# A change to a kernel

A Trainium2 kernel in Tile. Each change is traced through the code before it is run; then its result is given, and at the end why.

## The inputs

From the reference program:

~~~python
D_MODEL = 1024
BATCH = 1
SEQ = 512
DEPTH = 2
PLE_DIM = 256
R_HEADS = 4
R_DK = 64
R_DV = 128
R_CHUNK = 128
ROPE_BASE = 10000.0
M_HEADS = 4
M_DK = 64
M_DV = 128
M_CHUNK = 64
M_CONV = 4
AB_MIX = R_HEADS * R_DV + M_HEADS * M_DV
AB_SIZES = (R_HEADS * R_DK, R_HEADS * R_DK, R_HEADS * R_DV, R_HEADS * R_DV,
            M_HEADS * M_DK, M_HEADS * M_DK, M_HEADS * M_DV, M_HEADS * M_DV,
            M_HEADS, M_HEADS)
AB_COLS = sum(AB_SIZES)
N_HEADS = 16
N_KV_GROUPS = 2
HEAD_DIM = 64
CMP_BLOCK = 32
CMP_STRIDE = 16
CMP_HIDDEN = 256
SLC_BLOCK = 64
N_SELECT = 16
WINDOW = 512
Q_BLOCK = 128
NSA_SIZES = (N_HEADS * HEAD_DIM,) + (N_KV_GROUPS * HEAD_DIM,) * 6 + (N_HEADS * 3,)
NSA_COLS = sum(NSA_SIZES)
D_FF = 2816
FFN_CONV = 3
NEG = -1e30
BIG = 1e30
EPS = 1e-6
kernel_name = 'hybrid_retnet_mlstm_nsa_convffn'
~~~

The reference program's inputs, by name, type and shape:

~~~text
x: float32 [1, 512, 1024]
p: float32 [2, 1, 512, 256]
ab_norm_g: float32 [1, 1024]
ab_w_in: float32 [1, 1024, 3080]
ab_conv_w: float32 [1, 4, 512]
ab_conv_b: float32 [1, 512]
ab_ret_norm_g: float32 [1, 512]
ab_ig_b: float32 [1, 4]
ab_fg_b: float32 [1, 4]
ab_m_norm_g: float32 [1, 512]
ab_w_out: float32 [1, 1024, 1024]
nsa_norm_g: float32 [1, 1024]
nsa_w_in: float32 [1, 1024, 1840]
nsa_q_norm_g: float32 [1, 64]
nsa_k_norm_g: float32 [1, 3, 64]
nsa_cmp_pos_k: float32 [1, 32, 64]
nsa_cmp_pos_v: float32 [1, 32, 64]
nsa_cmp_w1k: float32 [1, 2048, 256]
nsa_cmp_w2k: float32 [1, 256, 64]
nsa_cmp_w1v: float32 [1, 2048, 256]
nsa_cmp_w2v: float32 [1, 256, 64]
nsa_gate_b: float32 [1, 48]
nsa_w_out: float32 [1, 1024, 1024]
ffn_norm_g: float32 [2, 1024]
ffn_w_up: float32 [2, 1024, 5632]
ffn_conv_w: float32 [2, 3, 2816]
ffn_conv_b: float32 [2, 2816]
ffn_w_down: float32 [2, 2816, 1024]
ple_w: float32 [2, 256, 1024]
ple_norm_g: float32 [2, 1024]
ple_gate_norm_g: float32 [2, 1024]
ple_w_gate: float32 [2, 1024, 1024]
~~~

## The kernel

This version passes the check below. Parts that the changes do not touch are left out, as marked.

~~~python
from collections import defaultdict
from contextlib import ExitStack, contextmanager
import numpy as np
import concourse.bass as bass
import concourse.tile as tile
from concourse import mybir
from concourse._compat import with_exitstack
from concourse.masks import make_identity
F32 = mybir.dt.float32
F32R = mybir.dt.float32r
BF16 = mybir.dt.bfloat16
I32 = mybir.dt.int32
AF = mybir.ActivationFunctionType
ALU = mybir.AluOpType
AX = mybir.AxisListType.X
PSUM = bass.MemoryType.PSUM
P = 128
T = 512
NTT = T // P
D = 1024
KD = D // P
FF = 2816
NF = FF // P
PARTS = ((0, 8), (8, 16), (16, 22))
EPS = 1e-6
NEG = -1e30
OFF = (0, 512, 1024, 896)
# ... lines 28 to 35 stand in the diff
C_AB, C_NSA, C_FFN, C_PLE, C_PLG = 0, 8, 16, 32, 48
C_FCW = 64
C_FCB = C_FCW + 2 * 3 * NF
C_ACW = C_FCB + 2 * NF
C_ACB = C_ACW + 4 * 4
C_IG = C_ACB + 4
C_FG = C_IG + 1
C_NGB = C_FG + 1
C_POS = C_NGB + 1
C_ABG = C_POS + 64
# ... lines 46 to 49 left out
class Trunk:
    def __init__(self, ctx, tc, ins, out):
        self.tc, self.nc, self.I, self.out = tc, tc.nc, ins, out
# ... lines 53 to 57 left out
        self.const = ctx.enter_context(tc.tile_pool(name="const", bufs=1))
        self.wp = ctx.enter_context(tc.tile_pool(name="wp", bufs=3))
        self.yp = ctx.enter_context(tc.tile_pool(name="yp", bufs=28))
        self.scp = ctx.enter_context(tc.tile_pool(name="scp", bufs=6))
        self.tiny = ctx.enter_context(tc.tile_pool(name="tiny", bufs=4))
        self.pp = ctx.enter_context(tc.tile_pool(name="pp", bufs=2, space=PSUM))
        self.ones = self.const.tile([P, P], F32, name="ones")
        nc.gpsimd.memset(self.ones, 1.0)
        self.cols0 = self.const.tile([P, KD], F32, name="cols0")
        self.cols = self.const.tile([P, NCOL], F32, name="cols")
        self.hp = ctx.enter_context(tc.tile_pool(name="hp", bufs=1))
        self.dram = ctx.enter_context(tc.tile_pool(name="dram", bufs=1, space=bass.MemoryType.DRAM))
        self.ep = ctx.enter_context(tc.tile_pool(name="ep", bufs=1))
        self.h = [None] * KD
        self.ident = self.const.tile([P, P], F32, name="ident")
        make_identity(nc, self.ident)
        nc.scalar.activation(self.small(1), self.ones[:, 0:1], AF.Copy)
    def behind(self, *engines):
        traced = self.nc.cur_bb.bb.instructions
        stack = ExitStack()
        for e in engines:
            stack.enter_context(self.tc.issue_after(next(i for i in reversed(traced) if i.engine == e.engine)))
        return stack
    @contextmanager
    def in_source_order(self, *engines):
        traced = self.nc.cur_bb.bb.instructions
        last = traced[-1]
        yield
        begin = next(k for k in reversed(range(len(traced))) if traced[k] is last) + 1
        kinds = [e.engine for e in engines]
        ahead = {}
        for i in traced[begin:]:
# ... lines 90 to 93 left out
    def pair(self, k, dtype):
        return self.hp.tile([P, 2, T], dtype, name=self.nm("hp"), tag=f"hp{k}")
    def fetch(self, src, pairs=range(KD // 2)):
        for k in pairs:
            t = self.pair(k, F32)
            for b in range(2):
                m = 2 * k + b
                self.nc.sync.dma_start(t[:, b], src[m * P : (m + 1) * P])
                self.h[m] = t[:, b]
    def slot(self, k, dtype=F32):
        return self.ep.tile([P, 2, T], dtype, name=self.nm("ep"), tag=f"ep{k}")
    def nm(self, s):
        self.uid += 1
        return f"{s}_{self.uid}"
    def col(self, c, p0=0, p1=P):
        return (self.cols0 if c < KD else self.cols)[p0:p1, c : c + 1]
    def ps(self, tag):
        return self.pp.tile([P, T], F32, name=self.nm("ps"), tag=tag, bufs=BANKS[tag])
# ... lines 112 to 114 left out
    def sc(self):
        return self.scp.tile([P, T], F32, name=self.nm("sc"), tag="sc")
    def y(self):
        return self.yp.tile([P, T], F32R, name=self.nm("y"), tag="y")
    def small(self, n, p=P):
        return self.tiny.tile([p, n], F32, name=self.nm("tiny"), tag=f"t{n}")
    def split(self, hi, lo, src, eng=None):
        self.nc.scalar.activation(hi, src, AF.Copy)
        (eng or self.nc.vector).tensor_tensor(lo, src, hi.bitcast(F32), ALU.subtract)
    def load_late(self, src):
        raw = self.wp.tile([P, 1024], F32, name=self.nm("wr"), tag="wr")
        hi = self.wp.tile([P, 1024], F32R, name=self.nm("wh"), tag="wh")
        lo = self.wp.tile([P, 1024], F32R, name=self.nm("wl"), tag="wl")
        with self.tc.high_priority(offset=AHEAD):
            self.nc.sync.dma_start(raw, src)
        return (hi, lo), lambda: self.nc.scalar.activation(hi, raw, AF.Copy), lambda: self.nc.gpsimd.tensor_tensor(lo, raw, hi.bitcast(F32), ALU.subtract)
    def load(self, src, n=1024, cuts=1):
        nc = self.nc
        eng = {"v": nc.vector, "g": nc.gpsimd}[self.lo_seq[0]]
        self.lo_seq = self.lo_seq[1:] + self.lo_seq[0]
        raw = self.wp.tile([P, 1024], F32, name=self.nm("wr"), tag="wr")
        hi = self.wp.tile([P, 1024], F32R, name=self.nm("wh"), tag="wh")
        lo = self.wp.tile([P, 1024], F32R, name=self.nm("wl"), tag="wl")
        with self.tc.high_priority(offset=AHEAD):
            for c in range(cuts):
                s = slice(n // cuts * c, n // cuts * (c + 1))
                nc.sync.dma_start(raw[:, s], src[:, s])
                self.split(hi[:, s], lo[:, s], raw[:, s], eng)
        return hi, lo
    def mm3(self, out, ah, al, bh, bl, first, last):
        mm = self.nc.tensor.matmul
        mm(out, ah, bh, start=first, stop=False)
        mm(out, ah, bl, start=False, stop=False)
        mm(out, al, bh, start=False, stop=last)
    def packed(self, src):
        raw = self.wp.tile([P, 1024], F32, name=self.nm("wr"), tag="wr")
        w = self.wp.tile([P, 1024], F32R, name=self.nm("wh"), tag="wh").rearrange("p (k c m) -> p k c m", k=KD, c=2)
# ... lines 152 to 185 left out
    def acc_square(self, n, k, src):
# ... lines 187 to 190 left out
        else:
            sq = self.sc()
            nc.scalar.activation(sq, src, AF.Square)
            eng = nc.vector if k == KD - 1 else nc.gpsimd
# ... lines 195 to 201 left out
        hi, lo = self.y(), self.y()
        nc.scalar.activation(hi, self.h[k], AF.Copy, scale=g)
# ... lines 204 to 216 left out
        ps = self.ps("o")
# ... lines 218 to 230 left out
    def ws(self, src, n, w=None, cols=slice(0, T)):
        hi, lo = w or self.load(src)
        ps = self.bank()[:, cols]
# ... lines 234 to 238 left out
        def __init__(self, trunk, src, n, ts=range(NTT)):
# ... lines 240 to 258 left out
    def out_products(self, w, m, oh, ol):
        hi, lo = w
        ps = self.bank()
        for k in range(4):
            s = slice((m % 2) * 512 + k * P, (m % 2) * 512 + (k + 1) * P)
            self.mm3(ps, hi[:, s], lo[:, s], oh[k], ol[k], k == 0, k == 3)
        return ps
    def out_add(self, m, ps):
        self.nc.vector.tensor_tensor(self.h[m], self.h[m], ps, ALU.add)
    def out_proj(self, src, half, oh, ol):
        for m in range(KD):
            self.out_piece(src, half, m, oh, ol)
    def ab_mixer(self):
        nc, I, tc = self.nc, self.I, self.tc
        with ExitStack() as ctx:
# ... lines 274 to 392 left out
            def square(num):
                sq = self.sc()
# ... lines 395 to 436 left out
            def key_columns(gi):
                pt = self.ps("b")
# ... lines 439 to 498 left out
            ss = [ret_probs(b) for b in banks]
# ... lines 500 to 507 left out
            sq = [ret_out(hd, ss[hd], gs[hd]) for hd in range(2)]
# ... lines 509 to 511 left out
            ss = [ret_probs(b) for b in banks]
# ... lines 513 to 518 left out
            sq = [ret_out(2 + x, ss[x], g) for x, g in enumerate((g2, g3))]
# ... lines 520 to 543 left out
            for c in range(2):
                banks = pair_scores(mqk, c, ("a", "a", "b"))
                ss = [lstm_probs(banks[x], es[2 * c + x]) for x in range(2)]
                sums = [key_sums(es[2 * c + x]) for x in range(2)]
# ... lines 548 to 567 left out
            pt = self.ps("b")
# ... lines 569 to 588 left out
    def nsa_mixer(self):
        nc, I, tc = self.nc, self.I, self.tc
        self.keep = self.dram.tile([D, T], F32, name="keep")
        for m in (0, 1, 4, 5):
            nc.sync.dma_start(self.keep[m * P : (m + 1) * P], self.h[m])
        with ExitStack() as ctx:
            np_ = ctx.enter_context(tc.tile_pool(name="nsa", bufs=1))
# ... lines 596 to 620 left out
            def pt_tile(shape):
                return np_.tile(shape, F32R, name=self.nm("pt"), tag="pt1", bufs=4)
# ... lines 623 to 637 left out
            def gate_columns(sg):
                pt = self.ps("b")
# ... lines 640 to 643 left out
            def kv_evac(ps4):
                ss = self.small(16)
                keys = []
                for t in range(NTT):
# ... lines 648 to 654 left out
                    nc.scalar.activation(v[:, :, :, 0:64], pz[:, :, 1], AF.Copy, scale=r)
                    nc.vector.scalar_tensor_tensor(v[:, :, :, 64:128], pz[:, :, 1], r, v[:, :, :, 0:64].bitcast(F32), ALU.mult, ALU.subtract)
                    sq = self.sc()[:, 0:256].rearrange("p (b g d) -> p b g d", b=2, g=2)
                    nc.gpsimd.tensor_tensor(sq, kk, kk, ALU.mult)
                    nc.vector.tensor_reduce(ss[:, 4 * t : 4 * t + 4].rearrange("p (b g) -> p b g", b=2), sq, AX, ALU.add)
                    keys.append(kk)
                nc.vector.tensor_scalar(ss, ss, 1.0 / 64, EPS, ALU.mult, ALU.add)
                r = self.rsqrt(ss, 16)
                for t in range(NTT):
# ... lines 664 to 670 left out
            def key_stack(t, kk):
                st = np_.tile([P, 2, 2, 3, 64], F32R, name=self.nm("st"), tag="p", bufs=2)
                nc.scalar.activation(st[:, :, :, 1], kk, AF.Copy)
                nc.vector.tensor_tensor(st[:, :, :, 2], kk, st[:, :, :, 1].bitcast(F32), ALU.subtract)
                nc.gpsimd.tensor_copy(st[:, :, :, 0], st[:, :, :, 2])
                for a in range(2):
                    pk = self.ps("b")
                    for g in range(2):
                        for b in range(2):
                            src = st[:, b, g, 1 - a : 3 - a].bitcast(F32).rearrange("p a d -> p (a d)")
                            nc.tensor.transpose(pk[:, (2 * g + b) * P : (2 * g + b + 1) * P], src, self.ident)
                    for g in range(2):
                        nc.scalar.activation(kst[a][g][:, :, t * P : (t + 1) * P], pk[:, g * 256 : g * 256 + 256].rearrange("p (b s) -> p b s", b=2), AF.Copy)
            def blocks(which, hT):
                xf = np_.tile([P, 16, 64], F32, name=self.nm("xf"), tag="p", bufs=2)
                xs = [pt_tile([P, 8, 2, 64]) for _ in range(2)]
# ... lines 687 to 689 left out
                for g in range(2):
                    gs = slice(64 * g, 64 * g + 64)
                    for j2 in range(2):
                        for hf in range(2):
                            c0 = C_POS + 32 * which + 16 * j2 + 8 * hf
                            pos = self.cols[gs, c0 : c0 + 8].unsqueeze(2).to_broadcast([64, 8, 31])
                            nc.vector.tensor_tensor(xf[64 * j2 : 64 * j2 + 64, 8 * hf : 8 * hf + 8, 32 * g : 32 * g + 31], view[gs, j2, :, hf : hf + 31], pos, ALU.add)
# ... lines 697 to 699 left out
            def hidden(which, xs):
                ph = self.ps("b")
                for c in range(4):
                    hi, lo = self.load(I["w1"][which, c])
# ... lines 704 to 712 left out
                hid = self.sc()
                nc.scalar.activation(hid[0:64, 0:256], ph[64:128, 0:256], AF.Copy)
                nc.vector.tensor_tensor(hid[0:64, 0:256], hid[0:64, 0:256], ph[0:64, 0:256], ALU.add)
                nc.scalar.activation(hid[0:64, 0:256], hid[0:64, 0:256], AF.Gelu_apprx_tanh)
                return hid
            def hidden_t(hid, times):
                pt = self.ps("b")
                for q in range(2):
                    nc.tensor.transpose(pt[:, 64 * q : 64 * q + 64], hid[0:64, P * q : P * q + P], self.ident[0:64, 0:64])
                hh, hl = [self.y()[:, 0 : P * times].rearrange("p (x r b) -> p x r b", x=4, b=32) for _ in range(2)]
                self.split(hh, hl, pt[:, 0:P].rearrange("p (x b) -> p x b", x=4).unsqueeze(2).to_broadcast([P, 4, times, 32]))
                return hh, hl
            def second(which, hh, hl):
                po = self.ps("o")
                for g in range(1 + which):
                    out = po[:, 64 * g : 64 * g + 64] if which else po[0:64, 0:64]
                    for q in range(2):
                        ws = slice(P * which + 64 * q, P * which + 64 * q + 64)
                        xs = slice(2 * q + g, 2 * q + g + 2 - which)
                        ah, al = [x[:, xs].rearrange("p x r b -> p (x r b)") for x in (hh, hl)]
                        self.mm3(out, ah, al, w2[:, 0, ws], w2[:, 1, ws], q == 0, q == 1)
                return po
            def cmp_keys(po):
                kr = self.sc()
                nc.scalar.activation(kr[0:64, 0:64], po[0:64, 0:64], AF.Copy)
                nc.vector.tensor_tensor(kr[0:64, 64:128], kr[0:64, 0:64], kr[0:64, 0:64], ALU.mult)
                ss = self.small(1)
                nc.vector.tensor_reduce(ss[0:64], kr[0:64, 64:128], AX, ALU.add)
                nc.vector.tensor_scalar(ss[0:64], ss[0:64], 1.0 / 64, EPS, ALU.mult, ALU.add)
                r = self.rsqrt(ss[0:64], 1, 64)
                nc.vector.scalar_tensor_tensor(kr[0:64, 64:128], kr[0:64, 0:64], r, gains[0:64, 1], ALU.mult, ALU.mult)
                st = np_.tile([64, 3, 64], F32R, name="stc")
                nc.scalar.activation(st[:, 1], kr[0:64, 64:128], AF.Copy)
                nc.vector.tensor_tensor(st[:, 2], kr[0:64, 64:128], st[:, 1].bitcast(F32), ALU.subtract)
                nc.vector.tensor_copy(st[:, 0], st[:, 2])
                return st
            def cmp_keys_t(st):
                pk = self.ps("b")
                for a in range(2):
                    src = st[:, 1 - a : 3 - a].bitcast(F32).rearrange("p a d -> p (a d)")
                    nc.tensor.transpose(pk[:, 64 * a : 64 * a + 64], src, self.ident[0:64, 0:64])
                nc.scalar.activation(kc.rearrange("p a n -> p (a n)"), pk[:, 0:P], AF.Copy)
            def cmp_values(po):
                tmp = self.sc()
                for g in range(2):
                    hi, lo = tmp[:, P * g : P * g + 64], tmp[:, P * g + 64 : P * g + P]
                    nc.scalar.activation(hi.bitcast(F32R), po[:, 64 * g : 64 * g + 64], AF.Copy)
                    nc.vector.tensor_tensor(lo, po[:, 64 * g : 64 * g + 64], hi, ALU.subtract)
                    both = tmp[:, P * g : P * g + P].unsqueeze(1).to_broadcast([P, 4, P])
                    nc.vector.tensor_tensor(vc[g], both, rows4.unsqueeze(2).to_broadcast([P, 4, P]), ALU.mult)
            def q_copy(ps, t0):
                both = self.slot(2 + t0 // 2)
                for i in range(2):
# ... lines 766 to 776 stand in the diff
                scale = lambda: nc.vector.tensor_scalar(r, r, 0.125, None, ALU.mult)
# ... lines 778 to 791 stand in the diff
                for t in range(NTT):
                    nc.tensor.transpose(pk[:, t * P : (t + 1) * P], sts[t][hd % 8 // 4][:, hd % 4].bitcast(F32).rearrange("p a d -> p (a d)"), self.ident)
# ... lines 794 to 800 stand in the diff
                    me.c, me.tag, me.ps, me.e, me.mx, me.sm = c, tag, {}, self.sc(), self.small(16), self.small(16)
                    me.e3 = me.e.rearrange("p (r n) -> p r n", n=32)
                def products(me, jp):
                    ps = me.ps[jp] = self.ps(me.tag).rearrange("p (j h a n) -> p j h a n", j=2, h=4, a=2)
                    g = slice(32 * (me.c // 2), 32 * (me.c // 2) + 32)
                    for jj in range(2):
                        j = 2 * jp + jj
                        for q in range(4):
                            nc.tensor.matmul(ps[:, jj, q], qs[4 * me.c + q][:, j * P : (j + 1) * P], kc[:, :, g], start=True, stop=True)
                def masked(me, jp):
                    js, ps = slice(2 * jp, 2 * jp + 2), me.ps[jp]
                    e4 = me.e.rearrange("p (j h n) -> p j h n", j=4, h=4)[:, js]
                    nc.vector.tensor_tensor(e4, ps[:, :, :, 0], maskc[:, js].unsqueeze(2).to_broadcast([P, 2, 4, 32]), ALU.add)
                    nc.vector.tensor_tensor(e4, e4, ps[:, :, :, 1], ALU.add)
                def maxima(me):
                    nc.vector.tensor_reduce(me.mx, me.e3, AX, ALU.max)
                def shift(me):
                    nc.gpsimd.tensor_tensor(me.e3, me.e3, me.mx.unsqueeze(2).to_broadcast([P, 16, 32]), ALU.subtract)
                def exp(me):
                    nc.scalar.activation(me.e, me.e, AF.Exp)
                def factors(me):
                    nc.vector.tensor_reduce(me.sm, me.e3, AX, ALU.add)
                    nc.vector.reciprocal(me.sm, me.sm)
                    sm3 = me.sm.rearrange("p (j h) -> p j h", j=4)
                    nc.vector.tensor_tensor(sm3, sm3, gate[:, :, 4 * me.c : 4 * me.c + 4, 0], ALU.mult)
                def scaled(me):
                    nc.gpsimd.tensor_tensor(me.e3, me.e3, me.sm.unsqueeze(2).to_broadcast([P, 16, 32]), ALU.mult)
                def turned(me):
                    me.pt = self.ps(me.tag)
                    for j in range(NTT):
                        nc.tensor.transpose(me.pt[:, j * P : (j + 1) * P], me.e[:, j * P : (j + 1) * P], self.ident)
                def high(me):
                    pcs[me.c] = [self.y(), self.y()]
                    nc.scalar.activation(pcs[me.c][0], me.pt, AF.Copy)
                def low(me):
                    nc.vector.tensor_tensor(pcs[me.c][1], me.pt, pcs[me.c][0].bitcast(F32), ALU.subtract)
            parts, unscaled = {}, []
            def scores(hd, j, bs):
                g, nb = hd // 8, len(bs)
                w = (j + 1) * P
                qt, br = qs[hd][:, j * P : w], slice(bs[0], bs[-1] + 1)
                nmx = np_.tile([P, nb], F32, name=self.nm("nmx"), tag=f"sm{nb}", bufs=4)
                if bs[0] == 0:
                    parts[j] = [np_.tile([P, 2], F32, name=self.nm("sm"), tag="sums", bufs=4), []]
                sm, prs = parts[j]
                pr = np_.tile([P, T], F32, name=self.nm("pr"), tag="pr", bufs=6)[:, 0 : nb * w].rearrange("p (b s) -> p b s", b=nb)
# ... lines 847 to 850 left out
                nc.vector.tensor_reduce(nmx, s, AX, ALU.max, negate=True)
                for b in range(nb):
                    nc.scalar.activation(pr[:, b], s[:, b], AF.Exp, bias=nmx[:, b : b + 1], accum_out=sm[:, bs[b] : bs[b] + 1])
                    prs.append(pr[:, b])
                if bs[-1] == 1:
                    unscaled.append((sm, prs, hd, j))
                return pr
            def scale(ended):
                for sm, prs, hd, j in ended:
                    nc.vector.reciprocal(sm, sm)
                    for b in range(2):
# ... lines 862 to 882 stand in the diff
                if hd not in pos:
                    pos[hd] = self.ps("o")
                    ch, cl = pcs[hd // 4]
                    nc.tensor.matmul(pos[hd], vc[g][:, q % 4], ch, start=True, stop=False)
                    nc.tensor.matmul(pos[hd][0:64], vc[g][:, q % 4, 0:64], cl, start=False, stop=False)
                po = pos[hd]
                for b in bs:
                    for i in reversed(range(2 * c + 2)):
                        if i == 2 * c + 1:
                            at, cols = slice(7, 8) if c else slice(2, 3), slice(256 * c + P, 256 * c + 256)
# ... lines 893 to 899 stand in the diff
            def out_copy(hd):
                if hd == 15:
                    part[2] = self.sc()
                    nc.scalar.activation(part[2][0:64], pos[hd][64:128], AF.Copy)
                    return
                whole = self.sc()
                nc.scalar.activation(whole, pos[hd], AF.Copy)
                if hd % 2 == 0:
                    part[0], part[1] = whole, self.sc()
                    nc.sync.dma_start(part[1][0:64], whole[64:128])
                else:
                    nc.sync.dma_start(part[0][64:128], whole[0:64])
                    nc.sync.dma_start(part[1][64:128], whole[64:128])
            def out_parts(hd):
                one, two = part[0], part[1]
                hi, lo = self.y(), self.y()
                outs[hd // 8][0].append(hi)
                outs[hd // 8][1].append(lo)
                if hd == 15:
                    return [
                        lambda: nc.vector.tensor_tensor(one[64:128], pos[hd][0:64], part[2][0:64], ALU.add),
                        lambda: nc.vector.tensor_tensor(one[0:64], one[0:64], two[0:64], ALU.add),
                        lambda: self.split(hi, lo, one),
                    ]
                return [
                    lambda: nc.gpsimd.tensor_tensor(one, one, two, ALU.add),
                    lambda: nc.gpsimd.tensor_copy(hi, one),
                    lambda: nc.gpsimd.tensor_tensor(lo, one, hi.bitcast(F32), ALU.subtract),
                ]
            self.lo_seq = "v"
            w2r = self.sc()
            nc.sync.dma_start(w2r[:, 0:256], I["w2"])
            w2 = np_.tile([P, 2, 256], F32R, name="w2")
            self.split(w2[:, 0], w2[:, 1], w2r[:, 0:256])
            hT, sg = thin()
            kv = self.Tokens(self, I["w_kv"], n)
# ... lines 936 to 941 left out
            q0 = self.Tokens(self, I["w_q"][0], n)
# ... lines 943 to 950 left out
            po = second(0, *hkt)
            st = cmp_keys(po)
            sts = []
            zq = [q_copy(q0.ps[0:2], 0), q_copy(q0.ps[2:4], 2)]
            ss = self.small(32)
            r, root = q_factor(ss)
            steps = [f for t in range(NTT) for f in q_sums(zq, ss, t, nc.vector)] + root
            for f in steps + [f for t in range(NTT) for f in q_norm(zq, r, t, sts, nc.vector)]:
                f()
            hv = hidden(1, xv)
            q1 = self.Tokens(self, I["w_q"][1], n)
            q1.steps(0, 2)
            hvt = hidden_t(hv, 4)
            cmp_keys_t(st)
            q1.steps(2, 3)
            qs, pcs = [], {}
            for hd in range(4):
                q_stack_copy(hd, q_stack_t(sts, hd, "b"))
            q1.steps(3, 4)
            cmp_values(second(1, *hvt))
            part, pts, pos, outs = [None] * 3, {}, {}, [([], []), ([], [])]
            comp = Compressed(0, "b")
            for f in (lambda: comp.products(0), lambda: comp.products(1), lambda: comp.masked(0), lambda: comp.masked(1), comp.maxima, comp.shift):
                f()
            sts1 = []
# ... lines 976 to 1052 stand in the diff
                        out_copy(hd)
                    if 0 <= step - LAG < len(seq):
                        hd, j, bs = seq[step - LAG]
                        lows = probs(hd, j, bs, live.pop(step - LAG))
                        if j % 2 == 0:
                            ready[step + VALUES_LAG].append((hd, j // 2, bs))
                    ended = unscaled[:]
                    unscaled.clear()
                    if step < len(seq):
                        live[step] = scores(*seq[step])
                    scale(ended)
# ... lines 1064 to 1081 stand in the diff
        with ExitStack() as ctx:
            fp = ctx.enter_context(tc.tile_pool(name=f"ffn{i}", bufs=1))
            n = self.norm_in(C_FFN + 8 * i)
            gt = {}
            def mm_up(f):
                self.cycle = ("a", "b")
                return self.ws(I["w_up"][i, f], n), self.ws(I["w_up"][i, NF + f], n)
            def act_up(f, pa, pb):
                a = fp.tile([P, T], F32, name=self.nm("a"), tag="a", bufs=3)
                nc.vector.tensor_tensor(a, pa, n.b, ALU.mult)
                c = self.sc()
                cw = C_FCW + 3 * NF * i + 3 * f
                nc.scalar.activation(c, a, AF.Identity, scale=self.col(cw + 2), bias=self.col(C_FCB + NF * i + f))
                nc.vector.scalar_tensor_tensor(c[:, 1:], a[:, 0 : T - 1], self.col(cw + 1), c[:, 1:], ALU.mult, ALU.add)
                nc.vector.scalar_tensor_tensor(c[:, 2:], a[:, 0 : T - 2], self.col(cw), c[:, 2:], ALU.mult, ALU.add)
# ... lines 1097 to 1099 left out
                hi = fp.tile([P, T], F32R, name=self.nm("gh"), tag="g", bufs=22)
                lo = fp.tile([P, T], F32R, name=self.nm("gl"), tag="g", bufs=22)
                self.split(hi, lo, c)
                gt[f] = (hi, lo)
            def down(part):
                f0, f1 = PARTS[part]
                for m in range(KD):
                    hi, lo = self.load(I["w_down"][i, m, :, f0 * P : f1 * P], (f1 - f0) * P)
                    ps = self.bank()
                    for f in range(f0, f1):
                        s = slice((f - f0) * P, (f - f0 + 1) * P)
                        self.mm3(ps, hi[:, s], lo[:, s], gt[f][0], gt[f][1], f == f0, f == f1 - 1)
                    nc.vector.tensor_tensor(self.h[m], self.h[m], ps, ALU.add)
            first = mm_up(0)
            e.back()
            self.norm_scale(n)
            act_up(0, *first)
            part = 0
            for f in range(1, NF):
                act_up(f, *mm_up(f))
                e.later(f - 1)
                if f == PARTS[part][1]:
                    down(part)
                    part += 1
            down(part)
            self.cycle = ("a",)
    class Embed:
        def __init__(self, trunk, i, place, away=None):
            self.k, self.i, self.place, self.away = trunk, i, place, away
            self.n, self.e = Norm(), []
        def step(self, m):
            if m == 0:
# ... lines 1132 to 1145 stand in the diff
            self.k.nc.scalar.activation(e, ps, AF.Copy)
            if self.away is not None:
                self.k.nc.sync.dma_start(self.away[m * P : (m + 1) * P], e)
            self.e.append(e)
        def back(self):
            tr = self.k
            if self.away is not None:
                self.e = [tr.y().bitcast(F32) for _ in range(KD)]
                for m in range(KD):
                    tr.nc.sync.dma_start(self.e[m], self.away[m * P : (m + 1) * P])
        def later(self, i):
            tr = self.k
            if i < KD:
                tr.acc_square(self.n, i, self.e[i])
            elif i == KD:
                tr.norm_scale(self.n)
            elif i <= 2 * KD:
                e = self.e[i - KD - 1]
                tr.nc.gpsimd.tensor_tensor(e, e, self.n.b, ALU.mult)
    def ple_gate(self, i, e, last):
        nc, I = self.nc, self.I
        n = self.norm_in(C_PLG + 8 * i)
        for m in range(KD):
            w = self.load(I["w_plg"][i, m])
            cuts = 2 if last and m == KD - 1 else 1
            for c in range(cuts):
# ... lines 1172 to 1175 left out
                t = self.sc()[:, cs]
# ... lines 1177 to 1179 left out
                nc.vector.tensor_tensor(self.h[m][:, cs], self.h[m][:, cs], t, ALU.add)
                if last:
# ... lines 1182 to 1191 left out
def _blocks(w):
    k, n = w.shape
# ... lines 1194 to 1196 left out
def _thin(w):
    return w.reshape(KD, P, -1).transpose(1, 0, 2).reshape(P, -1)
def _halves(w):
    return w.reshape(2, 4, P, 4, 2, P).transpose(0, 3, 2, 4, 1, 5).reshape(2, 4, P, 1024)
def _rotary():
# ... lines 1202 to 1208 left out
    for idx in range(4):
        for s in range(2):
            dec = np.exp(lg[(idx % 2) * 2 + s] * t) if idx < 2 else 0.125 * np.exp(-lg[(idx % 2) * 2 + s] * t)
# ... lines 1212 to 1215 left out
def _layout(v):
# ... lines 1217 to 1222 left out
    a["cols0"] = cols[:, 0:KD].copy()
# ... lines 1224 to 1234 left out
    for w, name in enumerate(("nsa_cmp_pos_k", "nsa_cmp_pos_v")):
# ... lines 1236 to 1256 left out
    a["w_q"] = np.stack([_rows(w[:, 0:512]), _rows(w[:, 512:1024])])
# ... lines 1258 to 1281 left out
~~~

## The check

Each version is built for the chip and then run in the instruction-level simulator with its race detector on. The run must end, and the outputs must be finite and agree with the reference within bounds. A version can fail by a data race, a semaphore race, a deadlock, NaN or inf, wrong values, a read of memory that it has not written, or a refusal by the build. The simulator fills memory that was never written with NaN and refuses most reads of bytes that still belong to an earlier tile. Tile gives a tile its slot at its first write; tiles of one tag take their slots in the order in which the code first writes them, while other ready work may be reordered; a deadlock over slots is found when the kernel is built.

## Change 1, to the kernel above

~~~diff
--- before.py
+++ after.py
@@ -28,8 +28,10 @@
 SPAN = 1280
 WARM = 10
 LAG, VALUES_LAG, OUT_WAIT = 4, 2, 3
+LAST_AT = (100, 102)
+PACE, SLACK = 1800, {"T": 2500, "V": 1000, "S": 1000, "G": 1500}
 EMBED_AT = (0, 1, 2, 6, 12, 17, 22, 27)
-OUT_AT = (60, 65, 70, 75, 80, 85, 99, 103)
+OUT_AT = (63, 67, 71, 75, 80, 86, 99, 103)
 UNITS = ((3, (0,)), (3, (1,)), (2, (0,)), (2, (1,)), (1, (0, 1)), (0, (0, 1)))
 BANKS = {"a": 4, "b": 3, "o": 1}
 AHEAD = 500
@@ -766,11 +768,11 @@
                     nc.scalar.activation(both[:, i], ps[i], AF.Copy, scale=n.r[:, t0 + i : t0 + i + 1])
                 return both
             def q_sums(zq, ss, t, eng):
-                z, sq = zq[t // 2][:, t % 2], self.sc()
-                return [
-                    lambda: eng.tensor_tensor(sq, z, z, ALU.mult),
-                    lambda: nc.vector.tensor_reduce(ss[:, 8 * t : 8 * t + 8], sq.rearrange("p (h d) -> p h d", h=8), AX, ALU.add),
-                ]
+                z, sq = zq[t // 2][:, t % 2], []
+                def squares():
+                    sq.append(self.sc())
+                    eng.tensor_tensor(sq[0], z, z, ALU.mult)
+                return [squares, lambda: nc.vector.tensor_reduce(ss[:, 8 * t : 8 * t + 8], sq[0].rearrange("p (h d) -> p h d", h=8), AX, ALU.add)]
             def q_factor(ss):
                 r, root = self.rsqrt_parts(ss, 32)
                 mean = lambda: nc.vector.tensor_scalar(ss, ss, 1.0 / 64, EPS, ALU.mult, ALU.add)
@@ -778,14 +780,15 @@
                 return r, [mean] + root + [scale]
             def q_norm(zq, r, t, sts, eng):
                 z = zq[t // 2][:, t % 2].rearrange("p (h d) -> p h d", h=8)
-                halves = [self.y().rearrange("p (h a d) -> p h a d", h=4, a=2) for _ in range(2)]
+                halves = []
                 sts.append(halves)
                 def high():
+                    halves.extend(self.y().rearrange("p (h a d) -> p h a d", h=4, a=2) for _ in range(2))
                     for c, st in enumerate(halves):
                         nc.scalar.activation(st[:, :, 0], z[:, 4 * c : 4 * c + 4], AF.Copy)
                 def low():
                     for c, st in enumerate(halves):
-                        nc.vector.tensor_tensor(st[:, :, 1], z[:, 4 * c : 4 * c + 4], st[:, :, 0].bitcast(F32), ALU.subtract)
+                        eng.tensor_tensor(st[:, :, 1], z[:, 4 * c : 4 * c + 4], st[:, :, 0].bitcast(F32), ALU.subtract)
                 return [lambda: eng.tensor_tensor(z, z, r[:, 8 * t : 8 * t + 8].unsqueeze(2).to_broadcast([P, 8, 64]), ALU.mult), high, low]
             def q_stack_t(sts, hd, tag):
                 pk = self.ps(tag)
@@ -794,7 +797,10 @@
                 return pk
             def q_stack_copy(hd, pk):
                 q = self.y()
-                nc.scalar.activation(q, pk, AF.Copy)
+                if hd % 2:
+                    nc.vector.tensor_copy(q, pk)
+                else:
+                    nc.scalar.activation(q, pk, AF.Copy)
                 qs.append(q)
             class Compressed:
                 def __init__(me, c, tag):
@@ -862,21 +868,21 @@
                         nc.gpsimd.tensor_scalar(prs[b], prs[b], sm[:, b : b + 1], gate[:, j, hd, 1 + b : 2 + b], ALU.mult, ALU.mult)
             def probs(hd, j, bs, pr):
                 c, w = j // 2, (j + 1) * P
-                for b in bs:
-                    if (hd, c, b) not in pts:
-                        pts[hd, c, b] = [np_.tile([P, 8 if c else 3, P], F32R, name=self.nm("pt"), tag=f"pt{c}", bufs=4) for _ in range(2)]
+                first = bs[0] if c else 0
+                if (hd, c, first) not in pts:
+                    shape = [P, 1, 8, P] if c else [P, 2, 3, P]
+                    tiles = [np_.tile(shape, F32R, name=self.nm("pt"), tag=f"pt{c}", bufs=4 if c else 2) for _ in range(2)]
+                    for b in bs:
+                        pts[hd, c, b] = tiles, 0 if c else b
                 pt = self.ps("b")
                 at = slice(j % 2, j % 2 + 2 * j + 1, 2) if c else slice(j, 2 * j + 1)
-                low = []
                 for n in range(len(bs)):
                     for i in range(j + 1):
                         nc.tensor.transpose(pt[:, n * w + i * P : n * w + (i + 1) * P], pr[:, n, i * P : (i + 1) * P], self.ident)
-                for n, b in enumerate(bs):
-                    hi, lo = [x[:, at] for x in pts[hd, c, b]]
-                    src = pt[:, n * w : (n + 1) * w].rearrange("p (i s) -> p i s", i=j + 1)
-                    nc.scalar.activation(hi, src, AF.Copy)
-                    low.append((lo, src, hi.bitcast(F32)))
-                return low
+                hi, lo = [x[:, :, at] for x in pts[hd, c, bs[0]][0]]
+                src = pt[:, 0 : len(bs) * w].rearrange("p (b i s) -> p b i s", b=len(bs), i=j + 1)
+                nc.scalar.activation(hi, src, AF.Copy)
+                return lo, src, hi.bitcast(F32)
             def values(hd, c, bs):
                 g, q = hd // 8, hd % 8
                 last = c == 0
@@ -893,7 +899,8 @@
                         else:
                             at, cols = slice(2 * i, 2 * i + 2), slice(256 * c, 256 * c + 256)
                         for part in (1, 0):
-                            src = pts[hd, c, b][part][:, at].rearrange("p a s -> p (a s)")
+                            tiles, n = pts[hd, c, b]
+                            src = tiles[part][:, n, at].rearrange("p a s -> p (a s)")
                             m = 64 if part else P
                             nc.tensor.matmul(po[0:m, cols], vv[i][:, b, g, 0:m], src, start=False, stop=last and b == 1 and i == 0 and part == 0)
                 return last
@@ -976,77 +983,101 @@
             zq = [q_copy(q1.ps[0:2], 0), q_copy(q1.ps[2:4], 2)]
             emb = self.Embed(self, 1, lambda m: self.y().bitcast(F32), self.dram.tile([D, T], F32, name="emb"))
             emb.inputs()
-            emb.w = self.load(I["w_ple"][1, 0])
-            todo = defaultdict(list)
-            def then(step, *fs):
-                for i, f in enumerate(fs):
-                    if f is not None:
-                        todo[step + i].append(f)
+            ew = [self.load(I["w_ple"][1, 0])]
+            seq = [(hd, *u) for hd in range(16) for u in UNITS]
+            todo, load = defaultdict(list), {e: defaultdict(int) for e in "TVSG"}
+            for step, (hd, j, bs) in enumerate(seq):
+                n, w = len(bs), len(bs) * (j + 1)
+                load["T"][step] += 110 * w + 60 * n
+                load["V"][step] += 150 + 135 * w
+                load["S"][step] += 350 * n + 107 * w
+                load["T"][step + LAG] += 110 * w
+                load["V"][step + LAG] += 150 + 135 * w
+                load["S"][step + LAG] += 150 + 107 * w
+                if bs[-1] == 1:
+                    load["V"][step + 1] += 150
+                    load["G"][step + 1] += 700 + 214 * (j + 1)
+                if j % 2 == 0:
+                    load["T"][step + LAG + VALUES_LAG] += 920 + 450 * (j == 2 and bs[0] == 0)
+                if j == 0:
+                    load["S"][step + LAG + VALUES_LAG + 1] += 600
+            def fits(e, step, n):
+                late = 0
+                for k in range(step + 12):
+                    late = max(0, late + load[e][k] + n * (k == step) - PACE)
+                    if k >= step and late > SLACK[e]:
+                        return False
+                return True
+            def then(step, *jobs):
+                for e, n, f in jobs:
+                    if f is None:
+                        step += n
+                        continue
+                    while not fits(e, step, n):
+                        step += 1
+                    load[e][step] += n
+                    todo[step].append(f)
+                    step += 1
+                return step
             def stack(sts, hd, s0):
                 got = []
-                then(s0, lambda: got.append(q_stack_t(sts, hd, "a")), lambda: q_stack_copy(hd, got[0]))
+                copy = "VS"[hd % 2 == 0], 620, lambda: q_stack_copy(hd, got[0])
+                last = then(s0, ("T", 440, lambda: got.append(q_stack_t(sts, hd, "b" if s0 < LAG else "a"))), copy)
+                assert last <= 6 * hd, ("stack", hd, last)
+                return last
             def comp_first(c, s0):
-                def begin():
-                    x = got["x"] = Compressed(c, "a")
-                    x.products(0)
-                def second():
-                    got["x"].products(1)
-                    got["x"].masked(0)
-                def third():
-                    got["x"].masked(1)
-                    got["x"].maxima()
                 got = {}
-                then(s0, begin, second, third, lambda: got["x"].shift(), None, lambda: got["x"].exp())
-                comp_last(got, s0 + 6)
-            def comp_last(got, s0):
+                x = lambda name, *a: lambda: getattr(got["x"], name)(*a)
+                last = then(s0, ("T", 530, lambda: (got.update(x=Compressed(c, "a")), got["x"].products(0))))
+                then(last, ("V", 840, x("masked", 0)))
+                last = then(last, ("T", 530, x("products", 1)), ("V", 840, x("masked", 1)))
+                last = comp_last(got, last, ("V", 680, x("maxima")), ("G", 1050, x("shift")), ("", 1, None))
+                assert last <= 24 * c + LAG + VALUES_LAG + 2, (c, last)
+            def comp_last(got, s0, *jobs):
                 x = lambda name: lambda: getattr(got["x"], name)()
-                then(s0, x("factors"), x("scaled"), None, x("turned"), x("high"), x("low"))
+                last = then(s0, *jobs, ("S", 630, x("exp")), ("V", 1100, x("factors")), ("G", 1050, x("scaled")), ("", 2, None), ("T", 440, x("turned")), ("S", 600, x("high")), ("V", 690, x("low")))
+                return last
             def late(step, src, use):
                 got = []
-                then(max(step - 7, 0), lambda: got.extend(self.load_late(src)), None, lambda: got[1](), lambda: got[2]())
-                then(step, lambda: use(got[0]))
+                todo[max(step - 8, 0)].append(lambda: got.extend(self.load_late(src)))
+                then(max(step - 6, 2), ("S", 1060, lambda: got[1]()), ("G", 1500, lambda: got[2]()))
+                todo[step].append(lambda: use(got[0]))
             def embed(m, s0):
                 got = []
-                then(s0, lambda: got.append(emb.products(m)), lambda: emb.keep(m, got[0]))
+                then(s0, ("T", 1360, lambda: got.append(emb.products(m, ew[m // 4]))), ("S", 600, lambda: emb.keep(m, got[0])))
             def out_first(m, s0):
                 got = []
-                then(s0, lambda: got.append(self.out_products(wo[m // 2], m, *outs[0])), None, lambda: self.out_add(m, got[0]))
+                then(s0, ("T", 2720, lambda: got.append(self.out_products(wo[m // 2], m, *outs[0]))), ("V", 690, lambda: self.out_add(m, got[0])))
             wo = {}
-            then(0, comp.exp)
-            comp_last({"x": comp}, 1)
-            for i in range(4):
-                stack(sts, 4 + i, 2 + 2 * i)
-            comp_first(1, 11)
+            for step, e, n, f in ((0, "S", 630, comp.exp), (1, "V", 1100, comp.factors), (2, "G", 1050, comp.scaled), (4, "T", 440, comp.turned), (5, "S", 600, comp.high), (6, "V", 690, comp.low)):
+                load[e][step] += n
+                todo[step].append(f)
+            comp_first(1, max(stack(sts, 4 + i, 2 + 2 * i) for i in range(4)) + 1)
             ss1 = self.small(32)
             r1, root1 = q_factor(ss1)
+            last = 0
             for t in range(NTT):
-                def sums(t=t):
-                    a, b = q_sums(zq, ss1, t, nc.gpsimd)
-                    a()
-                    then(10 + 2 * t + 2, b)
-                def norm(t=t):
-                    a, b, c = q_norm(zq, r1, t, sts1, nc.gpsimd)
-                    a()
-                    then(24 + 2 * t + 2, b, c)
-                then(10 + 2 * t, sums)
-                then(24 + 2 * t, norm)
-            then(19, lambda: [f() for f in root1[:2]], root1[2], root1[3], lambda: [f() for f in root1[4:]])
-            for i in range(4):
-                stack(sts1, 8 + i, 34 + 2 * i)
-                stack(sts1, 12 + i, 52 + 2 * i)
-            comp_first(2, 42)
-            comp_first(3, 61)
-            late(EMBED_AT[4], I["w_ple"][1, 1], lambda w: setattr(emb, "w", w))
+                a, b = q_sums(zq, ss1, t, nc.gpsimd)
+                last = max(last, then(3 + t, ("G", 1050, a), ("V", 690, b)))
+            for k in (0, 4, 7):
+                last = then(last, ("V", 600, lambda k=k: [f() for f in root1[k : k + (4 if k == 0 else 3)]]))
+            for t in range(NTT):
+                a, b, c = q_norm(zq, r1, t, sts1, nc.gpsimd)
+                ready_at = then(last + t, ("G", 1050, a), ("S", 800, b), ("G", 1300, c))
+            comp_first(2, max(stack(sts1, 8 + i, ready_at + 1 + i) for i in range(4)))
+            comp_first(3, max(stack(sts1, 12 + i, 52 + 2 * i) for i in range(4)) + 1)
+            late(EMBED_AT[4], I["w_ple"][1, 1], lambda w: ew.append(w))
             for i in range(4):
                 late(OUT_AT[2 * i], I["w_nso"][0, i], lambda w, i=i: wo.update({i: w}))
+            for i in range(2):
+                late(LAST_AT[i], I["w_nso"][1, i], lambda w, i=i: wo.update({4 + i: w}))
             for m in range(KD):
                 embed(m, EMBED_AT[m])
                 out_first(m, OUT_AT[m])
-            then(51, lambda: self.fetch(self.keep, (0, 2)))
-            seq = [(hd, *u) for hd in range(16) for u in UNITS]
+            todo[51].append(lambda: self.fetch(self.keep, (0, 2)))
             live, ready, done = {}, defaultdict(list), []
             with self.in_source_order(nc.tensor, nc.vector, nc.scalar, nc.gpsimd):
-                for step in range(len(seq) + LAG + VALUES_LAG + 8):
+                for step in range(len(seq) + 40):
                     lows, sums = [], done[:]
                     done.clear()
                     for hd in sums:
@@ -1064,18 +1095,23 @@
                     if sums == [15]:
                         for f in out_parts(15):
                             f()
-                    for lo, src, hi in lows:
-                        nc.vector.tensor_tensor(lo, src, hi, ALU.subtract)
+                    if lows:
+                        nc.vector.tensor_tensor(*lows, ALU.subtract)
                     for hd, c, bs in ready.pop(step, ()):
                         if values(hd, c, bs):
                             done.append(hd)
                             if hd % 2 and hd < 15:
-                                then(step + OUT_WAIT, lambda step=step, hd=hd: then(step + OUT_WAIT + 1, *out_parts(hd)))
+                                todo[step + OUT_WAIT].append(lambda step=step, hd=hd: then(step + OUT_WAIT + 1, *zip("GGG", (1290, 620, 1290), out_parts(hd))))
                     for f in todo.pop(step, ()):
                         f()
             assert not todo and not ready
             self.lo_seq = "v"
-            self.out_proj(I["w_nso"], 1, *outs[1])
+            for m in range(KD):
+                if m % 2 == 0:
+                    if m // 2 + 4 not in wo:
+                        with self.behind(nc.scalar, nc.vector):
+                            wo[m // 2 + 4] = self.load(I["w_nso"][1, m // 2])
+                self.out_add(m, self.out_products(wo[m // 2 + 4], m, *outs[1]))
         return emb
     def ffn(self, i, e):
         nc, I, tc = self.nc, self.I, self.tc
@@ -1132,14 +1168,14 @@
                 self.inputs()
             if m % 4 == 0:
                 self.w = self.k.load(self.k.I["w_ple"][self.i, m // 4])
-            self.keep(m, self.products(m))
+            self.keep(m, self.products(m, self.w))
         def inputs(self):
             self.p = [x.rearrange("p (k t) -> p k t", k=2) for x in self.k.load(self.k.I["pT"][self.i])]
-        def products(self, m):
+        def products(self, m, w):
             ps = self.k.bank()
             for k in range(2):
                 s = slice(((m % 4) * 2 + k) * P, ((m % 4) * 2 + k + 1) * P)
-                self.k.mm3(ps, self.w[0][:, s], self.w[1][:, s], self.p[0][:, k], self.p[1][:, k], k == 0, k == 1)
+                self.k.mm3(ps, w[0][:, s], w[1][:, s], self.p[0][:, k], self.p[1][:, k], k == 0, k == 1)
             return ps
         def keep(self, m, ps):
             e = self.place(m)
~~~

### Trace

1. Hunks in order.
 - Constants: `LAST_AT`, `PACE`, `SLACK`, new `OUT_AT`.
 - `q_sums`, `q_norm`: `sc` and `y` tiles are made inside the callbacks; `low` runs on `eng`.
 - `q_stack_copy`: odd heads use VectorE.
 - `probs`, `values`: tag `pt0` holds both branches in one tile, bufs 2; `pt1` becomes `[P,1,8,P]`, bufs 4.
 - Loop: a load-based placer `then`/`fits`, `late` at step-8, weights `wo[4]`, `wo[5]` loaded early, tail loop with `behind`.
 - `Embed.products` takes `w`.

2. Closures. `sts.append(halves)` stores an empty list that `high` extends; `q_stack_t` indexes it at execution. The first caller runs each `q_norm` triple fully before its stacks. Reduction reads `sq[0]` after `squares`. GpSimd now writes `st[:, :, 1]` from SBUF operands only (z, high part), so there is no PSUM operand. The VectorE copy reads PSUM and writes a 4-byte SBUF tile, which the Trainium skill permits. Closed.

3. Indices of pt. c=1, j=3: `at`=1,3,5,7; j=2: 0,2,4. c=0, j=1: `slice(1,3)`, j=0: `slice(0,1)`. Source `0:len(bs)*w` is 512 columns for j=3 and for j=1 with two branches, 256 for j=0, one bank. `values` reads 7, then 0..5 for c=1, and 2, then 0,1 for c=0; all are written in both hi and lo. With c=1 the stored n is 0, with c=0 it is b: both match the shape.

4. Slots of pt. For head h, `pt0` is written at 6h+8 and 6h+9 and read at 6h+11; the next head writes at 6h+14. For `pt1`, writes run 6h+4 to 6h+7, reads 6h+8 and 6h+9, next write 6h+10. Two and four slots suffice. The bytes are unchanged: 4·3 against 2·6 blocks.

5. Placer, base loads. Steady sums over six steps: T 8090, V 7800, S 8580, G 4940, against 10800, so jobs fit. Stacks 4..7: T at 2,4,6,8, copies at 3,5,7,9. Comp 1 starts at 11: products 11 and 12, masks 12 and 13, maxima 14 (V lateness 995), shift 15, exp 17, factors 18, scaled 19, turned 22, high 23, low 24. The limit is 32. It closes.

6. Sums for zq: G at 3,4,5,6; V at 4,7,15,19 (the window through step 14 rejects 9 to 14). Root groups then land at 21,22,23. Norms: G 24,25,28,31; S 25,26,29,32; final G 26,27,30,33. Equal jobs with later starts are monotone, so `ready_at`=34 covers all four t. Stacks 8..11 start at 35..38, copies by 39; limit 48. Comp 2 ends at 54 (limit 56). Stacks 12..15 end by 60; comp 3 ends at 75 (limit 80). No assert fires.

7. Are all root parts called? The slices cover indices 0 to 9 of `root1`. The length of `rsqrt_parts` is in lines left out, so this remains open.

8. Converted weights before use. Embed weight: S 6, G 7, use 12. `wo[0]`: S 57, G 58. `wo[1]`: S 65, G 66. `wo[2]`: 74, 75. `wo[3]`: 93, 94. `wo[4]`: step 94 gives S lateness 1261, so 95. `wo[5]`: step 96 gives 1284, so 97. All precede their matmuls.

9. Do three `wh` slots deadlock under source order? T jobs of 2720 slip past `OUT_AT`. m=0: 63 gives 3380, 64 gives 2580, 65 gives 2620, so 66. Then m=1 at 72, m=2 at 78, m=3 at 84, m=4 at 90, m=5 at 96 (1740). `wo[3]` takes the slot of `wo[0]`, free after 72; `wo[4]` that of `wo[1]`, free after 84; `wo[5]` that of `wo[2]`, last read at 96, while its first write is at 97. One step of margin, in the right direction. After the loop `wo[6]` follows `wo[3]`, last read about 103, and `wo[7]` follows `wo[4]`, read by m=0,1.

10. `sc` has 6 slots. Steps 12 to 15: sums t2, t3, comp 1's e, head 0's whole and `part[1]`: 5. Step 18: t3, e, whole 0, `part[1]`, whole 1: 5. Later heads with a comp hold at most 6. It closes on the visible holders.

11. `y` has 28. Step 39: qs 6, sts1 4, pcs 2, outs 4: 16. Step 59: qs 7, pcs 2, outs at most 8: 17. Outputs reach 16 near the end. No shortage.

12. PSUM tag a, 4 banks. Embed m=6 has T 22 and its copy slips to 31, m=7 has T 27 and copy 33; with turned at 22 to 24 and a scores bank the visible total is 3. At step 12 `masked(0)` stands before `products(1)`. Tag b: a stack at 2, comp 0 from 4 to 6 plus one probs bank: at most 2. No cycle, granted that the hidden scores lines take one bank.

13. Outputs. Head 7: values 53, callback 56, G jobs at 57,59,60, before m=0 at 66. Head 13 starts at 93, well inside 136 steps, so `not todo` holds. `part[0]` and `part[1]` are captured at values+3, before the next even copy at values+7. `ew[1]` is appended at 12 ahead of embed 4 in the same list.

14. Weighing. The riskiest new access is the first write of `wo[5]` into `wo[2]`'s slot, closed by step 97 after 96. The remaining doubt is the hidden length of `root1` and hidden holders of `sc`. No printed line leads to a fault, so the forecast is that the version passes.

Verdict before the run: it passes the check (chance of passing: 83 in 100).

### Result

The version passed the check.

## Why change 1 passed

A near version deadlocked:

~~~text
DeadlockException: Deadlock detected!
Tile wr_1764_8985 (needed by I-8988, InstDMACopy from kernel.py::142) is waiting for a slot of tag 'wr' of pool 'wp' (bufs=3); all of that tag's slots are held by wr_1703_8621, wr_1754_8917, wr_1759_8951.
Tile wh_1704_8622 (needed by I-8680, InstActivation from kernel.py::131) is waiting for a slot of tag 'wh' of pool 'wp' (bufs=3); all of that tag's slots are held by wh_1435_7603, wh_1517_7909, wh_1586_8172.
Tile ps_1737_8749 (needed by I-8750, InstMatmult from kernel.py::880) is waiting for a slot of tag 'b' of pool 'pp' (bufs=3); all of that tag's slots are held by ps_1722_8684, ps_1729_8707, ps_1736_8740.
[cut]
~~~

From that version to this one (the hunks that bear on the fault; 6 others are left out):

~~~diff
--- before.py
+++ after.py
@@ -29,7 +29,8 @@
 WARM = 10
 LAG, VALUES_LAG, OUT_WAIT = 4, 2, 3
-PACE, SLACK = 1800, 1000
+LAST_AT = (100, 102)
+PACE, SLACK = 1800, {"T": 2500, "V": 1000, "S": 1000, "G": 1500}
 EMBED_AT = (0, 1, 2, 6, 12, 17, 22, 27)
-OUT_AT = (60, 65, 70, 75, 80, 85, 99, 103)
+OUT_AT = (63, 67, 71, 75, 80, 86, 99, 103)
 UNITS = ((3, (0,)), (3, (1,)), (2, (0,)), (2, (1,)), (1, (0, 1)), (0, (0, 1)))
 BANKS = {"a": 4, "b": 3, "o": 1}
@@ -1005,9 +1006,12 @@
                 for k in range(step + 12):
                     late = max(0, late + load[e][k] + n * (k == step) - PACE)
-                    if k >= step and late > SLACK:
+                    if k >= step and late > SLACK[e]:
                         return False
                 return True
             def then(step, *jobs):
                 for e, n, f in jobs:
+                    if f is None:
+                        step += n
+                        continue
                     while not fits(e, step, n):
                         step += 1
~~~

The place at risk in the near version is the slot of tag `wh` (bufs=3) that `wo[3]`'s cast needs. `late` pins that cast near `OUT_AT[6]` - 6 = 93, while `then` may move the matmuls that free `wo[0]`.

In the near version `SLACK` was 1000 for every engine. A 2720 job then needs base load plus lateness of at most 2720 - 1800 = 920 below 1000, so at most 80. The T load per step repeats 830, 830, 2200, 1530, 1000, 1700 while scores run, so no such step fits. The first that does is about step 100, after the cast.

This matches the message: `wh_1704` (line 131) waits for `wh_1435`, `wh_1517`, `wh_1586`, likely `wo[0]` to `wo[2]`. `in_source_order` keeps each engine's order, so ScalarE stands at that cast. The three `b` banks likely await ScalarE copies behind it. TensorE stands at `ps_1737`, ahead of the matmuls that would free `wh`.

Here `"T": 2500` allows load plus lateness up to 1580. The products land at 66, 72, 78, 84, 90 and 96, so `wo[0]` is free after 72, `wo[1]` after 84 and `wo[2]` after 96. Casts come at 93, 95 and 97. The rule comes from the code and the message.

On a chip. No chip run of this version is shown, and a pass in the simulator leaves that open.

The trace in hindsight. The forecast was right. Step 9 decided it: it named the deadlock over three `wh` slots under source order and ran the placer to 66, 72, 78, 84, 90, 96. A recount gives the same steps, and 1740 at 96 once comp 3's `turned` job is included. Step 8's 1261 and 1284 also recount. Steps 7, 10 and 12 rested on left-out lines (`rsqrt_parts`, other `sc` holders, the scores bank). The pass settles those doubts. Step 9 did not ask what the old slack would have done.

To carry over. When a load-based placer may postpone the matmuls that free a rotating weight slot while the later weight's cast is placed by its own fixed time, compute the steps where the largest job can fit at all and compare its last read with the cast that reuses the slot.
